# A change to a kernel

A Trainium2 kernel in raw Bass. Each change is traced through the code before it is run; then its result is given, and at the end why.

## The inputs

From the reference program:

~~~python
D_MODEL = 2048
BATCH = 1
SEQ = 256
DEPTH = 2
DEC_BATCH = 8
DEC_SEQ = 1
PAST_LEN = 2048
PAGE_SIZE = 128
N_EVEN = (DEPTH + 1) // 2
N_ODD = DEPTH // 2
N_HEADS = 16
HEAD_DIM = 96
KV_HEADS = 4
HPG = N_HEADS // KV_HEADS
ATT_W = N_HEADS * HEAD_DIM
KVW = 2 * KV_HEADS * HEAD_DIM
CMP_BLOCK = 32
SEL_BLOCK = 64
SEL_RATIO = SEL_BLOCK // CMP_BLOCK
TOP_K = 16
WINDOW = 512
SEL_QBLK = 32
WIN_QBLK = 128
ROPE_THETA = 10000.0
SCALE = HEAD_DIM ** -0.5
FORCE = 1e9
NEG = -1e30
CONV_CH = D_MODEL // 4
CONV_W = 31
POOL_CH = D_MODEL // 4
POOL_WINDOWS = (2, 4, 8, 16)
POOL_GROUPS = len(POOL_WINDOWS)
POOL_GC = POOL_CH // POOL_GROUPS
POOL_STATE = max(POOL_WINDOWS) - 1
SGU_CH = D_MODEL - POOL_CH
SGU_GROUPS = 4
SGU_GC = SGU_CH // SGU_GROUPS
CHUNK = 128
D_FF = 4 * D_MODEL
ALPHA = (2 * DEPTH) ** 0.25
BETA = (8 * DEPTH) ** -0.25
LN_EPS = 1e-5
EVEN_IN = ATT_W + 3 * KVW + 3 * N_HEADS + 2 * CONV_CH
EVEN_CAT = ATT_W + CONV_CH
ODD_IN = POOL_CH + 2 * SGU_CH
~~~

The reference program's inputs, by name, type and shape:

~~~text
x_prompt: float32 [1, 256, 2048]
x_sample: float32 [8, 1, 2048]
cache_cmp_kv: float32 [1, 160, 128, 2, 4, 96]
cache_sel_kv: float32 [1, 160, 128, 2, 4, 96]
cache_win_kv: float32 [1, 8, 512, 2, 4, 96]
state_conv: float32 [1, 8, 30, 512]
state_pool: float32 [1, 8, 15, 512]
page_table: int32 [8, 16]
w_in_even: float32 [1, 2048, 4912]
w_out_even: float32 [1, 2048, 2048]
cmp_pe_k: float32 [1, 32, 96]
cmp_pe_v: float32 [1, 32, 96]
cmp_w_k: float32 [1, 96, 96]
cmp_w_v: float32 [1, 96, 96]
conv_w: float32 [1, 31, 512]
conv_b: float32 [1, 512]
conv_ln_g: float32 [1, 512]
conv_ln_b: float32 [1, 512]
w_in_odd: float32 [1, 2048, 3584]
w_out_odd: float32 [1, 2048, 2048]
pool_w: float32 [1, 4, 128, 128]
pool_scale: float32 [1, 512]
sgu_ln_g: float32 [1, 1536]
sgu_ln_b: float32 [1, 1536]
sgu_w: float32 [1, 4, 128, 128]
sgu_b: float32 [1, 4, 128]
mlp_w1: float32 [2, 2048, 8192]
mlp_w2: float32 [2, 8192, 2048]
ln_mix_g: float32 [2, 2048]
ln_mix_b: float32 [2, 2048]
ln_ffn_g: float32 [2, 2048]
ln_ffn_b: float32 [2, 2048]
~~~

## The kernel

This version passes the check below. Parts that the changes do not touch are left out, as marked.

~~~python
import numpy as np
import concourse.bass as bass
from concourse import mybir
from concourse.alu_op_type import AluOpType as ALU
from contextlib import ExitStack
from collections import namedtuple
from itertools import islice
F32 = mybir.dt.float32
F32R = mybir.dt.float32r
I32 = mybir.dt.int32
ACT = mybir.ActivationFunctionType
AX = mybir.AxisListType
D = 2048
SEQ = 256
NB = 8
NT = SEQ + NB
KT = D // 128
# ... lines 18 to 28 left out
EPS = 1e-5
# ... lines 30 to 32 left out
G_EIN, G_EOUT, G_MLP0, G_OIN, G_OOUT, G_MLP1, G_END = 0, 10, 14, 46, 53, 57, 89
# ... lines 34 to 58 left out
def build(nc, io):
    with ExitStack() as ctx:
        base = nc.sbuf_base + (-nc.sbuf_base) % 32
        room = (nc.sbuf_usable_end - base) // 128 * 128 - 128
        ctx.enter_context(nc.sbuf_tensor("whole_buffer", [128, room // 4], F32))
        class Region:
            def __init__(self, start, end):
                self.next, self.end, self.at = start, end, {}
            def __call__(self, name, shape, dt=F32):
                size = 4
                for n in shape[1:]:
                    size *= n
                self.at[name] = self.next
                self.next += size + (-size) % 32
                assert self.next <= self.end, (name, "over by", self.next - self.end)
                return nc.alloc_sbuf_tensor_at(name, shape, dt, offset=base + self.at[name])
# ... lines 75 to 78 left out
        stage = new("stage", [128, 4, NT])
# ... lines 80 to 97 left out
        a_yacc, a_sq = new.at["yacc"], new.at["sq"]
# ... lines 99 to 153 left out
        c2 = Region(region_c, region_b)
# ... lines 155 to 157 left out
        ktp = c2("ktp", [HD, 2, 2, SEQ])
# ... lines 159 to 165 left out
        def part(i):
            g, kind, sub = i // 6, i // 3 % 2, i % 3
            return g, kind, min(sub, 1), (0, 0, 2)[sub], (4, 2, 2)[sub]
        def k_landed(u):
            return 16 * sum(1 if v < 8 else 2 for v in range(u % 4, u + 1, 4))
        def v_landed(u):
            return 16 * sum(1 if v < 8 else 2 for v in range(u % 5, u + 1, 5))
        o = Region(region_a, a_yacc)
        pext = o("pext", [128, 4, 15 + SEQ])
# ... lines 175 to 190 stand in the diff
        pd = o("pd", [128, 4, NT])
        w1s = o("w1s", [128, SEQ + 15])
        psa = ctx.enter_context(nc.psum_tensor("psa", [128, 4, 512], F32))
        psm = ctx.enter_context(nc.psum_tensor("psm", [128, 4, 512], F32))
        s = Semaphores(*[ctx.enter_context(nc.semaphore(n)) for n in SEMS])
        raw = [s.raw0, s.raw1, s.raw2, s.raw3]
        pg = [s.pg0, s.pg1, s.pg2, s.pg3]
        kin = [s.k0, s.k1, s.k2, s.k3]
# ... lines 199 to 201 left out
        def C(name, lo=0, hi=None, parts=128):
            return const[0:parts, OFF[name] + lo:OFF[name] + (CONST[name] if hi is None else hi)]
        def Pm(name, lo=0, hi=None, parts=128):
            return param[0:parts, POFF[name] + lo:POFF[name] + (PARAM[name] if hi is None else hi)]
        ident = C("ident")
# ... lines 207 to 214 left out
        def _(sp):
            def weights(G, p):
                if not (isinstance(G, int) and G == 0):
                    sp.wait_ge(s.lo_ready, 4 * G + p - 3)
                sp.dma_start(wraw[:, p, :], io.w[bass.ds(G, 1), p].rearrange("a q n -> q (a n)")).then_inc(raw[p], 16)
            def pages(j, r):
                ids = [sp.value_load(ptab[0:1, bass.ds(j * PAGES + 2 * r + q, 1)], min_val=0, max_val=io.cmp.shape[0] - 1)
# ... lines 222 to 244 left out
            for u in range(40):
# ... lines 246 to 253 left out
                for q in range(2):
                    i = page_id(r, 4 * c + q)
                    sp.dma_start(kbuf[:, u % 4, q, :], io.selk[bass.ds(i, 1)].rearrange("a d n -> d (a n)")).then_inc(kin[u % 4], 16)
            for u in range(40):
# ... lines 258 to 265 left out
                for q in range(2):
                    i = page_id(r, 4 * c + q)
                    sp.dma_start(vbuf[:, u % 5, q, :], io.selv[bass.ds(i, 1)].rearrange("a q n -> q (a n)")).then_inc(vin[u % 5], 16)
# ... lines 269 to 282 left out
        def _(pool):
# ... lines 284 to 291 left out
            for n in range(4):
                m = 5 if n < 2 else 4
                pool.dma_start(bass.AP(io.o_kv_s.tensor, 128 * n, [[3 * KVW, NB], [512, m], [1, 128]]),
                               tsam[32 * n + 24:32 * n + 32, 3:3 + m, :]).then_inc(s.stored, 16)
            pool.wait_ge(s.rope_done, 1)
            pool.dma_start(io.o_rot[0], rows[:, 2, :]).then_inc(s.stored, 16)
            pool.dma_start(io.o_rot[1], rows[:, 3, :]).then_inc(s.stored, 16)
            pool.wait_ge(s.bank_done, 4 * G_EOUT)
            pool.dma_start(tri[:].rearrange("p a b -> p (a b)"), io.tri).then_inc(s.tri_in, 16)
            for u in range(8, 40):
                if u == 20:
                    pool.wait_ge(s.glu_done, 8)
                    pool.dma_start(io.o_conv_p, uext[:, :, SEQ:SEQ + CONV_W - 1]).then_inc(s.stored, 16)
                    pool.dma_start(io.o_conv_s, usx[:].rearrange("p c b w -> p (c b w)")).then_inc(s.stored, 16)
                pool.wait_ge(s.k_used, u - 3)
                for q in (2, 3):
                    at = PAGES * (u % 8) + 4 * (u // 8 - 1) + q
                    i = pool.value_load(ptab[0:1, at:at + 1], min_val=0, max_val=io.cmp.shape[0] - 1)
                    pool.dma_start(kbuf[:, u % 4, q, :], io.selk[bass.ds(i, 1)].rearrange("a d n -> d (a n)"))\
                        .then_inc(kin_p[u % 4], 16)
            for u in range(8, 40):
                pool.wait_ge(s.v_used, u - 4)
                for q in (2, 3):
                    at = PAGES * ((u - 8) // 4) + 4 * (u % 4) + q
                    i = pool.value_load(ptab[0:1, at:at + 1], min_val=0, max_val=io.cmp.shape[0] - 1)
                    pool.dma_start(vbuf[:, u % 5, q, :], io.selv[bass.ds(i, 1)].rearrange("a q n -> q (a n)"))\
# ... lines 318 to 321 left out
            for r in range(NB):
                pool.wait_ge(s.bank_done, 4 * (G_MLP0 + 1 + 3 * r))
                pool.dma_start(io.o_win[r], io.win[r, 1:512]).then_inc(s.win_out, 16)
            pool.wait_ge(s.x_ready, 64)
            nc.gpsimd.memset(pext[:, :, 0:15], 0.0).then_inc(s.padded, 1)
            pool.dma_start(psx[:].rearrange("p c b w -> p (c b w)"), io.stpool).then_inc(s.pool_in, 16)
            pool.wait_ge(s.z_tot, 2)
            pool.dma_start(wst[:].rearrange("p g i -> p (g i)"), io.sguw).then_inc(s.odd_in, 16)
# ... lines 330 to 345 stand in the diff
            mm = nc.tensor.matmul
            def group(G, hi, lo, xbase=None, hooks=None, w=NT):
                nt = tiles(G)
                for p in range(4):
                    pe.wait_ge(s.lo_ready, 4 * G + p + 1)
                    if xbase is not None:
                        pe.wait_ge(xbase[0], min(xbase[1] + 4 * (p + 1), xbase[2]) if len(xbase) > 2 else xbase[1] + 4 * (p + 1))
                    for n in range(nt):
                        if p == 0 and not (isinstance(G, int) and G == 0):
                            pe.wait_ge(s.bank_free, 4 * G - 3 + n)
                        for kk in range(4):
# ... lines 357 to 360 left out
                            mm(out, wh, hi[:, k, 0:w], start=(k == 0), stop=False)
                            mm(out, wh, lo[:, k, 0:w], start=False, stop=False)
                            last = mm(out, wl, hi[:, k, 0:w], start=False, stop=(k == KT - 1))
                        if p == 3:
                            last.then_inc(s.bank_done, 1 if n < nt - 1 else 5 - nt)
                        elif n == nt - 1:
# ... lines 367 to 369 left out
            def t_pair(j, half):
                pe.wait_ge(s.bank_free, 4 * j)
                if not (isinstance(j, int) and j == 1 and half == 0):
                    pe.wait_ge(s.tok_copied, 2 * j - 2 + half)
                for n in range(2):
                    for t in range(2):
                        last = nc.tensor.transpose(psm[:, 0, (2 * n + t) * 128:(2 * n + t + 1) * 128],
                                                   stage[:, 2 * half + n, 128 * t:128 * t + 128], ident)
# ... lines 378 to 420 left out
            def gates():
# ... lines 422 to 425 left out
                mm(psm[0:32, 0, 96:144], hg[0:48, 4, NT - 32:NT], ident[0:48, 0:48], start=True, stop=True).then_inc(s.gate_tr, 1)
# ... lines 427 to 454 left out
            def last_hooks(p, n):
# ... lines 456 to 463 left out
                if p == 3 and n == 3:
                    pe.wait_ge(s.rows_copied, 1)
                    nc.tensor.transpose(psm[0:HD, 0, 256:384], rows[:, 0, :], ident).then_inc(s.q_tr, 1)
            group(8, xhi, xlo, None, last_hooks)
            def query_hooks(p, n):
                if n < 2:
                    return
                if p == 0:
# ... lines 472 to 474 left out
                    nc.tensor.transpose(psm[0:HD, 0, 128:256], rows[:, 1, :], ident).then_inc(s.q_tr, 1)
# ... lines 476 to 483 left out
                if p == 3:
                    pe.wait_ge(s.lift_done, 1)
                    pe.wait_ge(s.rows_copied, 1)
                    mm(psm[:, 1, 0:NCB], C("gsum"), plift[:], start=True, stop=True).then_inc(s.cmp_gs, 1)
                    nc.tensor.transpose(psm[:, 2, 0:128], pcx[:], ident).then_inc(s.pc_tr, 1)
# ... lines 489 to 630 left out
            for g in range(KVH):
                for t in range(2):
                    if g or t:
                        pe.wait_ge(s.o_read, 2 * g + t)
                    mm(psm[:, 2, 0:KW], pct[32 * g:32 * g + 32, t, :], cvblk[32 * g:32 * g + 32, :], start=True, stop=True).then_inc(s.pv_mm, 1)
# ... lines 636 to 718 left out
            for k in range(12):
                if k >= 2:
                    pe.wait_ge(s.cat_src, k - 1)
# ... lines 722 to 730 left out
            def shift_hook(L):
                def hook(p, n):
                    if p == 0 and n == 3:
                        pe.wait_ge(s.z_sum, L + 1)
                        mm(psm[:, 0, 0:NT], ones, s1[:], start=True, stop=True).then_inc(s.z_mean, 1)
                return hook
            def total_hook(L):
                def hook(p, n):
                    if p == 1 and n == 1:
                        pe.wait_ge(s.z_part, L + 1)
                        mm(psm[:, 0, 0:NT], ones, s1[:], start=True, stop=True)
                        mm(psm[:, 1, 0:NT], ones, s2[:], start=True, stop=True).then_inc(s.z_tot, 1)
                return hook
            def mean_hook(p, n):
                if p == 0 and n == 3:
                    pe.wait_ge(s.z_sum, 4)
                    mm(psm[:, 0, 0:NT], ones, s1[:], start=True, stop=True).then_inc(s.z_mean, 1)
            def norm():
# ... lines 749 to 754 left out
                mm(psm[:, 1, 0:NT], ones, sq[:, KT - 1, :], start=False, stop=True).then_inc(s.z_tot, 1)
# ... lines 756 to 779 left out
                    norm()
            group(G_EOUT, xhi, xlo, (s.x_ready, 20, 32))
            group(G_EOUT + 1, xhi, xlo)
            group(G_EOUT + 2, xhi, xlo, None, shift_hook(0))
            group(G_EOUT + 3, xhi, xlo)
            mlp(G_MLP0, 1, 32, 1)
            group(G_OIN, xhi, xlo, (s.x_ready, 48), total_hook(1), WX)
            group(G_OIN + 1, xhi, xlo, None, None, WX)
# ... lines 788 to 832 stand in the diff
            group(G_OIN + 6, xhi, xlo, None, mix_hook, WX)
            group(G_OOUT, xhi, xlo, (s.x_ready, 64))
            group(G_OOUT + 1, xhi, xlo)
            group(G_OOUT + 2, xhi, xlo, None, shift_hook(2))
            group(G_OOUT + 3, xhi, xlo)
            mlp(G_MLP1, 3, 80, 65)
        @block.scalar
        def _(act):
            A = nc.scalar.activation
            def split(G, p):
                act.wait_ge(raw[p], 16 * (G + 1))
                if not (isinstance(G, int) and G == 0 and p < 2):
                    if p == 0:
                        act.wait_ge(s.piece_done, 3 * G)
                    elif p == 1:
                        act.wait_ge(s.bank_done, 4 * G)
                    else:
                        act.wait_ge(s.piece_done, 3 * G + p - 1)
                A(whi[:, p % 2, :], wraw[:, p, :], ACT.Copy).then_inc(s.hi_ready, 1)
            def root(n, v):
                act.wait_ge(s.std_in, n)
                A(v, v, ACT.Sqrt).then_inc(s.std_out, 1)
# ... lines 855 to 860 left out
            for q in range(4):
                act.wait_ge(s.x_in, 16)
                A(xhi[:, 4 * q:4 * q + 4, 0:NT], x[:, 4 * q:4 * q + 4, :], ACT.Copy).then_inc(s.x_hi, 1)
            split(0, 0)
            def page_out(j):
# ... lines 866 to 868 left out
                A(psumv[:, bass.ds(j, 1), :], psm[:, 2, 0:KW].rearrange("p (a n) -> p a n", a=1), ACT.Copy).then_inc(s.act_step, 1)
                A(psums[:], psm[:, 2, 0:KW], ACT.Copy).then_inc(s.pg_evac, 1)
            def stage_group(G, nt=4):
                for n in range(nt):
# ... lines 873 to 876 left out
                    A(stage[:, n, :], psa[:, n, 0:NT], ACT.Copy).then_inc(s.bank_free, 1)
# ... lines 878 to 883 left out
            def ts_copy(j):
                act.wait_ge(s.ts_ready, j)
                A(tsam[:, bass.ds(j - 1, 1), :], psm[:, 1, 0:128].rearrange("p (a n) -> p a n", a=1), ACT.Copy).then_inc(s.ts_copied, 1)
# ... lines 887 to 906 left out
            def glu_a(n, bank, G):
                act.wait_ge(s.bank_done, 4 * G + bank + 1)
                A(uext[:, n, CONV_W - 1:], psa[:, bank, 0:SEQ], ACT.Copy).then_inc(s.act_step, 1)
# ... lines 910 to 918 left out
            A(tg[:], psm[0:32, 0, 96:144], ACT.Copy).then_inc(s.gate_copied, 1)
            A(gt[:].rearrange("p t n -> p (t n)"), psm[:, 0, 0:96], ACT.Copy).then_inc(s.gate_copied, 1)
# ... lines 921 to 923 left out
            A(rows[:, 0, :], psm[:, 2, 0:HD], ACT.Copy).then_inc(s.act_step, 1)
            A(sg[:, 0:3], psm[:, 0, 144:147], ACT.Copy).then_inc(s.act_step, 1)
            A(rows[:, 1:6, :].rearrange("p a d -> p (a d)"), psm[:, 2, 0:480], ACT.Copy).then_inc(s.rows_copied, 1)
# ... lines 927 to 931 left out
            A(qtr[:], psm[0:HD, 0, 256:384], ACT.Copy).then_inc(s.qt_copied, 1)
# ... lines 933 to 940 left out
            A(bass.AP(pflat.tensor, pflat.offset, [list(pflat.ap[0]), [32, KVH], [132, NB], [1, 4]]),
              psm[:, 2, 0:128].rearrange("p (g a b) -> p g a b", g=KVH, b=4), ACT.Copy).then_inc(s.pc_copied, 1)
            act.wait_ge(s.pk_mm, 1)
            A(sump[:], psm[0:HD, 3, 0:32], ACT.Copy).then_inc(s.act_step, 1)
# ... lines 945 to 949 left out
            def flip_copy(dst, parts=128, cols=512):
                n = flips["n"]
                act.wait_ge(s.t_mm, n + 1)
                A(dst, psm[0:parts, n % 2, 0:cols], ACT.Copy).then_inc(s.t_cp, 1)
# ... lines 954 to 963 left out
            A(ckp[:], psm[0:HD, 2, 0:32], ACT.Copy).then_inc(s.pk_copied2, 1)
# ... lines 965 to 968 left out
            for r in range(NB):
                if r == 0:
                    act.wait_ge(s.ov_mm, 1)
                    A(ovr[:], psm[:, 3, 0:HD], ACT.Copy).then_inc(s.ov_copied, 1)
                if r == 1:
                    act.wait_ge(s.ov_tr, 1)
                    A(ocs, psm[0:HD, 3, 128:256], ACT.Copy).then_inc(s.ov_turned, 1)
                if r == 2:
                    act.wait_ge(s.ocmp_mm, 1)
                    A(ocf[:], psm[:, 3, 256:256 + HD], ACT.Copy).then_inc(s.ocmp_copied, 1)
# ... lines 979 to 989 left out
            for i in range(25):
# ... lines 991 to 1029 left out
                if i == 14:
                    for n in range(4):
                        act.wait_ge(s.conv_y, n + 1)
                        A(hg[:, n, :], stage[:, n, :], ACT.Square).then_inc(s.conv_sq, 1)
                if i == 16:
                    root(1, rstd[:])
                if i == 17:
                    for n in range(4):
                        act.wait_ge(s.conv_y, 4 + n + 1)
                        A(hg[:, n, :], stage[:, n, :], ACT.Sigmoid).then_inc(s.conv_sig, 1)
            def cat_high(i, k):
                act.wait_ge(s.cat_src, i + 1)
                A(xhi[:, k, 0:NT], stage[:, i % 4, :], ACT.Copy).then_inc(s.cat_hi, 1)
            act.wait_ge(s.o_row, 1)
            act.wait_ge(s.conv_z, 1)
            for i in range(4):
                A(xhi[:, 12 + i, 0:NT], stage[:, i, :], ACT.Copy).then_inc(s.cat_hi, 1)
# ... lines 1047 to 1052 left out
            def residual(i, src, scale):
                act.wait_ge(s.x_in, 32)
                A(yacc[:, 4 * i:4 * i + 4, :], src[:, 4 * i:4 * i + 4, :], ACT.Copy, scale=scale).then_inc(s.y_init, 1)
            def first_groups(G0, n, scale):
                later(G0)
                act.wait_ge(s.stored, 16 * n)
                for i in range(4):
                    residual(i, x, scale)
                split(G0 + 1, 0)
                split(G0 + 1, 1)
                later(G0 + 1)
                split(G0 + 2, 0)
                split(G0 + 2, 1)
# ... lines 1066 to 1068 left out
            def fold(L):
                G2 = (G_MLP0, G_OIN, G_MLP1)[L] - 2
                G3, Gn = G2 + 1, G2 + 2
                def high(k0):
                    act.wait_ge(s.z_cent, 4 * L + 4)
                    for k in range(k0, k0 + 4):
                        A(xhi[:, k, 0:NT], yacc[:, k, :], ACT.Identity, scale=gain(L, k)).then_inc(s.z_hi, 1)
                later(G2)
                A(xhi[:, :, NT:NT + 2], Pm("ln", 32 * L, 32 * L + 32).rearrange("p (a k) -> p k a", a=2), ACT.Copy).then_inc(s.z_edge, 1)
# ... lines 1078 to 1111 left out
            def norm(G):
# ... lines 1113 to 1120 left out
                for k0, m in CHUNKS:
                    for k in range(k0, k0 + m):
                        act.wait_ge(s.ln_norm, k0 + m)
                        A(x[:, k, :], yacc[:, k, :], ACT.Identity, scale=gain(3, k),
                          bias=Pm("ln", 96 + 16 + k, 96 + 17 + k)).then_inc(s.ln_x, 1)
# ... lines 1126 to 1133 left out
            def hidden(G, g, m, hb, first=None):
                later_with(G, first)
                split(G + 1, 0)
                for n in range(4):
# ... lines 1138 to 1140 left out
                    A(stage[:, n, :], stage[:, n, :], ACT.Relu, bias=gb[:, n, 1:2]).then_inc(s.relu_done, 1)
                    act.wait_ge(s.relu_done, hb + 4 * m + n)
                    A(stage[:, n, :], stage[:, n, :], ACT.Square).then_inc(s.sq_done, 1)
                    act.wait_ge(s.sq_done, hb + 4 * m + n)
                    A(hhi[:, bass.ds(4 * g + n, 1), :], stage[:, n:n + 1, :], ACT.Copy).then_inc(s.hh_done, 1)
# ... lines 1146 to 1172 left out
            spread_root(1, G_OIN)
            split(G_OIN + 1, 0)
            act.wait_ge(s.pool_in, 16)
            act.wait_ge(s.padded, 2)
            for n in range(4):
                if n == 1:
                    split(G_OIN + 1, 1)
                act.wait_ge(s.ev_done, 64 + n + 1)
                A(pext[:, n, 15:], stage[:, n, 0:SEQ], ACT.Identity, bias=gb[:, n, 1:2]).then_inc(s.act_step, 1)
# ... lines 1182 to 1193 stand in the diff
                    act.wait_ge(s.piece_done, 3 * (G_OIN + 6) + p + 1)
                else:
                    act.wait_ge(s.bank_done, 4 * G_OOUT)
# ... lines 1197 to 1226 stand in the diff
        def _(dve):
            V = nc.vector
            steps = {"n": 0, "roots": 0}
            def inverse_root(ins, v):
                steps["roots"] += 1
                ins.then_inc(s.std_in, 1)
                dve.wait_ge(s.std_out, steps["roots"])
                step(V.reciprocal(v, v))
            def step(ins):
                steps["n"] += 1
                ins.then_inc(s.dve_step, 1)
                dve.wait_ge(s.dve_step, steps["n"])
            def split(G, p):
                dve.wait_ge(s.hi_ready, 4 * G + p + 1)
                V.tensor_tensor(wlo[:, p % 2, :], wraw[:, p, :], whi[:, p % 2, :].bitcast(F32), ALU.subtract).then_inc(s.lo_ready, 1)
# ... lines 1242 to 1253 left out
            def tok_copy(j, half):
                dve.wait_ge(s.tok_pair, 2 * j - 1 + half)
                dst = tok[:, :, bass.ds((j - 1) * 512 + 256 * half, 256)].rearrange("p t (n c) -> p n t c", n=2)
                V.tensor_copy(dst, psm[:, 0, :].rearrange("p (n t c) -> p n t c", n=2, t=2)).then_inc(s.tok_copied, 1)
            V.memset(st[:], 0.0).then_inc(s.hid_ready, 1)
            for q in range(4):
                dve.wait_ge(s.x_hi, q + 1)
                V.tensor_tensor(xlo[:, 4 * q:4 * q + 4, 0:NT], x[:, 4 * q:4 * q + 4, :], xhi[:, 4 * q:4 * q + 4, 0:NT].bitcast(F32),
                                ALU.subtract).then_inc(s.x_ready, 4)
# ... lines 1263 to 1324 left out
            turn = [bc(C(n).rearrange("p (a d) -> p a d", a=1), 128, 3, 48) for n in ("coss", "sins")]
# ... lines 1326 to 1341 left out
            V.tensor_scalar(pcmp[:], pcmp[:], st[:, 0:1], None, ALU.subtract).then_inc(s.cmp_p, 1)
# ... lines 1343 to 1353 left out
            for t in range(2):
                ins = V.tensor_tensor(cprod[:, t, :].rearrange("p (a g d) -> p a g d", a=2, g=KVH),
# ... lines 1356 to 1394 left out
            for n in range(4):
                V.tensor_tensor(uext[:, n, CONV_W - 1:], uext[:, n, CONV_W - 1:], hg[:, n, 0:SEQ], ALU.mult).then_inc(s.glu_done, 1)
                V.tensor_tensor(usx[:, n, :, CONV_W - 1], unew[:, n, :], hg[:, n, SEQ:NT], ALU.mult).then_inc(s.glu_done, 1)
# ... lines 1398 to 1405 left out
            def taps(m):
                for w, n in islice(tap_order, m):
# ... lines 1408 to 1410 left out
                    else:
                        ins = V.scalar_tensor_tensor(stage[:, n, 0:SEQ], uext[:, n, w:w + SEQ], tap, stage[:, n, 0:SEQ],
# ... lines 1413 to 1417 left out
            def bank_out(c):
                dve.wait_ge(s.k_used, 8 * c + 8)
                if c == 0:
# ... lines 1421 to 1425 left out
                    V.tensor_scalar(st[:, 3:4], st[:, 2:3], st[:, 9:10], None, ALU.subtract).then_inc(s.win_ready, 1)
# ... lines 1427 to 1445 left out
            for t in range(2):
                ins = V.scalar_tensor_tensor(pc[:, t], psa[:, 3, 128 * t:128 * t + 128].rearrange("p (m n) -> p m n", n=8), SCALE,
# ... lines 1448 to 1459 left out
            for t in range(2):
                ins = V.tensor_tensor(pc[:, t], pc[:, t],
# ... lines 1462 to 1502 left out
            def collect(i):
# ... lines 1504 to 1516 left out
                ins = V.tensor_tensor(dst, dst, otmp[:, 0:w], ALU.add)
# ... lines 1518 to 1539 left out
            for i in range(26):
# ... lines 1541 to 1574 left out
                if i == 18:
                    for n in range(4):
                        dve.wait_ge(s.conv_sig, n + 1)
                        ins = V.tensor_tensor(stage[:, n, :], stage[:, n, :], hg[:, n, :], ALU.mult)
# ... lines 1579 to 1607 left out
            def group_sum(i, first, done):
                pair = sq[:, 14:16, :]
                step(V.tensor_tensor(pair, yacc[:, 4 * i:4 * i + 2, :], yacc[:, 4 * i + 2:4 * i + 4, :], ALU.add))
                if first:
                    ins = V.tensor_tensor(s1[:], sq[:, 14, :], sq[:, 15, :], ALU.add)
                else:
                    step(V.tensor_tensor(sq[:, 14, :], sq[:, 14, :], sq[:, 15, :], ALU.add))
                    ins = V.tensor_tensor(s1[:], s1[:], sq[:, 14, :], ALU.add)
# ... lines 1616 to 1619 left out
            def fold(G0, L, y):
# ... lines 1621 to 1633 left out
                for i in range(4):
                    v = yacc[:, 4 * i:4 * i + 4, :]
                    V.tensor_tensor(v, v, along(mean, 4), ALU.subtract).then_inc(s.z_cent, 1)
# ... lines 1637 to 1649 left out
                def low(k0):
                    for k in range(k0, k0 + 4):
                        dve.wait_ge(s.z_hi, KT * L + k + 1)
                        V.scalar_tensor_tensor(xlo[:, k, 0:NT], yacc[:, k, :], Pm("ln", 32 * L + k, 32 * L + k + 1),
                                               xhi[:, k, 0:NT].bitcast(F32), ALU.mult, ALU.subtract).then_inc(s.x_ready, 1)
# ... lines 1655 to 1686 left out
            def evict(G, n, count):
# ... lines 1688 to 1690 left out
                V.scalar_tensor_tensor(stage[:, n, :], mean[:], gb[:, n, 0:1], psa[:, n, 0:NT], ALU.mult, ALU.add).then_inc(s.bank_free, 1)
                dve.wait_ge(s.bank_free, 4 * G + n + 1)
                V.tensor_tensor(stage[:, n, :], stage[:, n, :], rstd[:], ALU.mult).then_inc(s.ev_done, 1)
# ... lines 1694 to 1697 left out
            def final_groups(G0, y):
# ... lines 1699 to 1710 left out
                def center(i):
                    v = yacc[:, 4 * i:4 * i + 4, :]
                    V.tensor_tensor(v, v, along(mean, 4), ALU.subtract).then_inc(s.z_cent, 1)
# ... lines 1714 to 1763 left out
            def hidden(G, g, m, hb, first=None):
# ... lines 1765 to 1771 left out
                for n in range(4):
                    dve.wait_ge(s.hh_done, hb + 4 * m + n)
                    V.tensor_tensor(hlo[:, bass.ds(4 * g + n, 1), :], stage[:, n:n + 1, :],
                                    hhi[:, bass.ds(4 * g + n, 1), :].bitcast(F32), ALU.subtract).then_inc(s.hid_ready, 1)
# ... lines 1776 to 1802 left out
            def odd_evict(g):
                for n in range(4):
                    if g >= 1:
                        dve.wait_ge(s.od_done, 4 * (g - 1) + n + 1)
                    evict(G_OIN + g, n, 64 + 4 * g + n + 1)
            W = SEQ + 15
            def pool_sums(g):
                w = 2 << g
                src, n = pext[:, g, :], 1
                for lev in range(g + 1):
                    dst = (w1s, w2s)[lev % 2]
                    lo = 2 * n - 1
                    step(V.tensor_tensor(dst[:, lo:W], src[:, lo:W], src[:, lo - n:W - n], ALU.add))
                    src, n = dst, 2 * n
                step(V.tensor_tensor(pd[:, g, 0:16], src[:, 15:31], C("poolr", 16 * g, 16 * g + 16), ALU.mult))
                V.tensor_tensor(pd[:, g, 0:16], pd[:, g, 0:16], pext[:, g, 15:31], ALU.subtract)
                V.scalar_tensor_tensor(pd[:, g, 16:SEQ], src[:, 31:W], 1.0 / w, pext[:, g, 31:W], ALU.mult, ALU.subtract)
# ... lines 1820 to 1857 stand in the diff
                                ALU.subtract).then_inc(s.x_ready, 4)
            def odd_evict(g, n):
# ... lines 1860 to 1877 stand in the diff
            for g in range(1, 5):
                G = G_OIN + g
                split(G, 2)
                whole(1, g - 1)
# ... lines 1882 to 1934 stand in the diff
_KV = 3 * KVW
def host_constants():
    c = np.zeros((128, NCONST), np.float32)
    def put(name, a):
        c[:, OFF[name]:OFF[name] + CONST[name]] = np.asarray(a, np.float32).reshape(-1, CONST[name])
    i = np.arange(128)
    put("ident", np.eye(128))
# ... lines 1942 to 1946 left out
    half = HD // 2
    inv = np.power(np.float32(10000.0), -np.arange(half, dtype=np.float32) / np.float32(half)).astype(np.float32)
# ... lines 1949 to 1953 left out
    put("coss", np.broadcast_to(np.cos(angs), (128, half)))
    put("sins", np.broadcast_to(np.sin(angs), (128, half)))
# ... lines 1956 to 2014 left out
    ins = dict(
        w=np.concatenate(groups, 0),
        x=tokens.T.reshape(KT, 128, NT).transpose(1, 0, 2).reshape(128, KT * NT),
        const=const, tri=tri, param=par,
        pe=np.tile(np.concatenate([v["cmp_pe_k"][0], v["cmp_pe_v"][0]], 1), (4, 1)),
        ptab=v["page_table"].reshape(1, NB * PAGES),
# ... lines 2021 to 2033 left out
    ins = {k: np.ascontiguousarray(a) for k, a in ins.items()}
# ... lines 2035 to 2041 left out
    io = namedtuple("Arrays", list(dram))(**dram)
# ... lines 2043 to 2059 left out
~~~

## The check

Each version is built for the chip and then run in the instruction-level simulator with its race detector on. The run must end, and the outputs must be finite and agree with the reference within bounds. A version can fail by a data race, a semaphore race, a deadlock, NaN or inf, wrong values, a read of memory that it has not written, or a refusal by the build. The simulator fills memory that was never written with NaN and refuses most reads of bytes that still belong to an earlier tile. The race detector takes semaphore waits and drains, with what follows from them, as order. Queue order serves between TensorE's matmuls and transposes, except in the row-tile case below; on another engine it does not order a compute instruction's write after an earlier compute instruction's read, whatever the distance. It also counts as data races, when nothing orders them, two engines on one PSUM bank and 32-partition quadrant, reads included; two matmuls from different row tiles of one tiling mode into one bank and quadrant; and two Pool instructions in which different Q7 cores both read or both write the same 16 partitions, the cores being counted from each operand's start partition. A wait on an engine's compute instruction covers its earlier compute instructions. Most reads of SBUF or PSUM bytes last written under another tensor's name are refused, padding included.

## Change 1, to the kernel above

~~~diff
--- before.py
+++ after.py
@@ -175,16 +175,18 @@
         psx = o("psx", [128, 4, NB, 16])
         ub = o("ub", [128, 12, NT])
         vtok = o("vtok", [128, 2, 1536])
-        bst = o("bst", [128, 12, 8])
+        bst = o("bst", [128, 9, 8])
         ws0 = o("ws0", [128, 4])
         w3s = o("w3s", [128, NB])
         w2s = o("w2s", [128, SEQ + 15])
         o = Region(a_yacc, a_sq)
+        mixb = o("mixb", [128, 12, NT])
+        o = Region(a_sq, room)
         lng = o("lng", [128, 1536])
         lnb = o("lnb", [128, 1536])
-        o = Region(a_sq, room)
-        mixb = o("mixb", [128, 12, NT])
-        vsam = o("vsam", [NB, 1536])
+        lngs = o("lngs", [128, 384])
+        lnbs = o("lnbs", [128, 384])
+        vsam = o("vsam", [128, 384])
         wst = o("wst", [128, 4, 128])
         sgub = o("sgub", [128, 4, 128])
         pw = o("pw", [128, 4, 128])
@@ -330,16 +332,19 @@
             pool.dma_start(sgub[:].rearrange("p g i -> p (g i)"), bass.AP(io.sgub.tensor, 0, [[0, 128], [1, 512]])).then_inc(s.odd_in, 16)
             pool.dma_start(pw[:].rearrange("p g i -> p (g i)"), io.poolw).then_inc(s.odd_in, 16)
             pool.dma_start(ws0[:], io.sguw0).then_inc(s.odd_in, 16)
-            pool.wait_ge(s.x_fin, KT)
-            pool.dma_start(lng[:], bass.AP(io.sgulg.tensor, 0, [[0, 128], [1, 1536]])).then_inc(s.pool_in, 16)
-            pool.dma_start(lnb[:], bass.AP(io.sgulb.tensor, 0, [[0, 128], [1, 1536]])).then_inc(s.pool_in, 16)
+            pool.dma_start(lng[:], bass.AP(io.sgulg.tensor, 0, [[0, 128], [1, 1536]])).then_inc(s.odd_in, 16)
+            pool.dma_start(lnb[:], bass.AP(io.sgulb.tensor, 0, [[0, 128], [1, 1536]])).then_inc(s.odd_in, 16)
+            for j in range(4):
+                pool.dma_start(lngs[32 * j:32 * j + 32, :], bass.AP(io.sgulg.tensor, 384 * j, [[0, 32], [1, 384]])).then_inc(s.odd_in, 16)
+                pool.dma_start(lnbs[32 * j:32 * j + 32, :], bass.AP(io.sgulb.tensor, 384 * j, [[0, 32], [1, 384]])).then_inc(s.odd_in, 16)
             pool.wait_ge(s.od_done, 4)
             pool.dma_start(io.o_pool_p, pext[:, :, SEQ:SEQ + 15]).then_inc(s.stored, 16)
             pool.dma_start(io.o_pool_s, psx[:].rearrange("p c b w -> p (c b w)")).then_inc(s.stored, 16)
             pool.wait_ge(s.vn_done, 1)
             pool.dma_start(io.o_vn_p, vtok[:, 1, :]).then_inc(s.stored, 16)
-            pool.dma_start(io.o_vn_s, vsam[:]).then_inc(s.stored, 16)
-            pool.wait_ge(s.stored, 16 * 12)
+            for j in range(4):
+                pool.dma_start(io.o_vn_s[:, 384 * j:384 * j + 384], vsam[32 * j + 24:32 * j + 32, :]).then_inc(s.stored, 16)
+            pool.wait_ge(s.stored, 16 * 15)
             pool.wait_ge(s.win_out, 16 * NB)
         @block.tensor
         def _(pe):
@@ -788,45 +793,47 @@
             def v_rows(n, half):
                 pe.wait_ge(s.od_done, 4 * (2 + n))
                 if n and not half:
-                    pe.wait_ge(s.vcopied, 3 * n)
+                    pe.wait_ge(s.vcopied, 2 * n)
                 for i in range(2):
                     for t in range(2):
                         last = nc.tensor.transpose(psm[:, half, (2 * i + t) * 128:(2 * i + t + 1) * 128],
                                                    stage[:, 2 * half + i, 128 * t:128 * t + 128], ident)
-                last.then_inc(s.vtr, 1)
                 if half:
                     for i in range(4):
-                        last = nc.tensor.transpose(psm[0:NB, 2, 128 * i:128 * i + 128], stage[:, i, SEQ:NT], ident)
-                    last.then_inc(s.vtr, 1)
+                        j, c = (4 * n + i) // 3, 128 * ((4 * n + i) % 3)
+                        last = mm(psm[32 * j:32 * j + 32, 2, c:c + 128], stage[:, i, NT - 32:NT], ident, start=True, stop=True)
+                last.then_inc(s.vtr, 1)
             def v_hook(n):
                 return lambda p, c: v_rows(n, p) if c == 3 and p < 2 else None
             def pool_hook(p, c):
                 if p == 0 and c == 3:
                     pe.wait_ge(s.pool_d, 4)
-                    pe.wait_ge(s.vcopied, 9)
+                    pe.wait_ge(s.vcopied, 7)
                     for g in range(4):
                         last = mm(psm[:, g, 0:NT], pw[:, g, :], pd[:, g, :], start=True, stop=True)
                     last.then_inc(s.pool_mm, 1)
-            def mixing(n):
-                if n >= 2:
-                    pe.wait_ge(s.mix_ev, n - 1)
-                for t in range(2):
-                    last = mm(psm[:, n % 2, 128 * t:128 * t + 128], vtok[:, t, 128 * n:128 * n + 128], wst[:, n // 3, :],
-                              start=True, stop=True)
+            def mixing(i):
+                if i >= 3:
+                    pe.wait_ge(s.mix_ev, 2 * i - 4)
+                for n in (2 * i, 2 * i + 1):
+                    for t in range(2):
+                        c = 256 * (n % 2) + 128 * t
+                        last = mm(psm[:, (0, 1, 3)[i % 3], c:c + 128], vtok[:, t, 128 * n:128 * n + 128], wst[:, n // 3, :],
+                                  start=True, stop=True)
                 last.then_inc(s.mix_mm, 1)
             def mix_hook(p, c):
-                i = 4 * (p - 2) + c
-                if not 0 <= i < 6:
-                    return
-                if i == 0:
+                if (p, c) == (0, 1):
                     pe.wait_ge(s.wst_done, 1)
                     pe.wait_ge(s.vn_done, 1)
                     pe.wait_ge(s.cat_src, 16)
                     for n in range(12):
-                        last = nc.tensor.transpose(psm[:, 2, 8 * n:8 * n + 8], vsam[:, 128 * n:128 * n + 128], ident[0:NB, 0:NB])
+                        r = 32 * (n // 3) + 24
+                        last = mm(psm[:, 2, 8 * n:8 * n + 8], vsam[:, 128 * (n % 3):128 * (n % 3) + 128], ident[:, r:r + 8],
+                                  start=True, stop=True)
                     last.then_inc(s.sgs_tr, 1)
-                mixing(2 * i)
-                mixing(2 * i + 1)
+                if (p, c) in MIX_AT:
+                    mixing(MIX_AT.index((p, c)))
+            MIX_AT = ((0, 1), (0, 2), (0, 3), (1, 2), (1, 3), (2, 2))
             for n in range(3):
                 group(G_OIN + 2 + n, xhi, xlo, None, v_hook(n), WX)
             group(G_OIN + 5, xhi, xlo, None, pool_hook, WX)
@@ -1182,12 +1189,9 @@
                 A(psx[:, n, :, 15:16], stage[:, n, SEQ:NT].rearrange("p (b a) -> p b a", a=1), ACT.Identity, bias=gb[:, n, 1:2])\
                     .then_inc(s.od_done, 1)
             def v_copy(n, half):
-                act.wait_ge(s.vtr, 3 * n + half + 1)
+                act.wait_ge(s.vtr, 2 * n + half + 1)
                 A(vtok[:, :, 512 * n + 256 * half:512 * n + 256 * half + 256].rearrange("p t (n c) -> p n t c", n=2),
                   psm[:, half, :].rearrange("p (n t c) -> p n t c", n=2, t=2), ACT.Copy).then_inc(s.vcopied, 1)
-                if half:
-                    act.wait_ge(s.vtr, 3 * n + 3)
-                    A(vsam[:, 512 * n:512 * n + 512], psm[0:NB, 2, :], ACT.Copy).then_inc(s.vcopied, 1)
             def cat_high(p, src, k0):
                 act.wait_ge(s.cat_src, 12 + 4 * p + 4)
                 if p < 3:
@@ -1197,30 +1201,40 @@
                 A(xhi[:, 4 * p:4 * p + 4, 0:NT], src[:, k0:k0 + 4, :], ACT.Copy).then_inc(s.cat_hi, 4)
             for g in range(1, 7):
                 G = G_OIN + g
+                if g == 4:
+                    root(4, bst[:, 0:4, 7])
+                if g == 5:
+                    root(5, bst[:, 4:9, 7])
                 split(G, 2)
                 if 2 <= g < 5:
                     v_copy(g - 2, 0)
                 if g == 5:
-                    root(4, bst[:, 0:8, 7])
-                    root(5, bst[0:NB, 8:12, 7])
+                    act.wait_ge(s.pool_mm, 1)
+                    for i in range(4):
+                        A(pd[:, i, :], psm[:, i, 0:NT], ACT.Identity, scale=Pm("psc", i, i + 1)).then_inc(s.cat_src, 1)
                 if g == 6:
                     cat_high(0, pd, 0)
                 split(G, 3)
                 if 2 <= g < 5:
                     v_copy(g - 2, 1)
+                if g == 4:
+                    A(vsam[:], psm[:, 2, 0:384], ACT.Copy).then_inc(s.vcopied, 1)
                 if g < 5:
                     whole(1, g - 1, x, s.x_fin)
+                if g == 6:
+                    cat_high(1, mixb, 0)
                 split(G + 1, 0)
+                if g == 6:
+                    cat_high(2, mixb, 4)
                 for n in range(4):
                     if n == 1:
                         split(G + 1, 1)
                     act.wait_ge(s.ev_done, 64 + 4 * g + n + 1)
                     dst = ub[:, 4 * (g - 4) + n, :] if g >= 4 else stage[:, n, :]
                     A(dst, stage[:, n, :], ACT.Gelu_apprx_tanh, bias=gb[:, n, 1:2]).then_inc(s.od_done, 1)
-            for p in range(1, 4):
-                cat_high(p, mixb, 4 * p - 4)
+            cat_high(3, mixb, 8)
             act.wait_ge(s.x_ready, 80)
-            first_groups(G_OOUT, 12, 1.0)
+            first_groups(G_OOUT, 15, 1.0)
             fold(2)
             mlp(G_MLP1, 3, 65)
         @block.vector
@@ -1820,38 +1834,40 @@
                 step(V.reduce_sum(w3s[:], psx[:, g, :, 16 - w:16], AX.X))
                 V.scalar_tensor_tensor(pd[:, g, SEQ:NT], w3s[:], 1.0 / w, psx[:, g, :, 15], ALU.mult, ALU.subtract)\
                     .then_inc(s.pool_d, 1)
-            def v_part(i):
-                n = 128 if i < 8 else NB
-                v = vtok[:, i // 4, 384 * (i % 4):384 * (i % 4) + 384] if i < 8 else vsam[:, 384 * (i - 8):384 * (i - 8) + 384]
-                return n, v
-            def v_stats(part):
-                for i in (part, 4 + part, 8 + part):
-                    n, v = v_part(i)
-                    ins = V.bn_stats(bst[0:n, i, 0:6], v)
+            def v_part(part, t):
+                return vtok[:, t, 384 * part:384 * part + 384] if part < 4 else vsam[:]
+            def v_stats(*parts):
+                blocks = [(part, t) for part in parts for t in range(2 if part < 4 else 1)]
+                for part, t in blocks:
+                    ins = V.bn_stats(bst[:, 2 * part + t, 0:6], v_part(part, t))
                 step(ins)
-                for i in (part, 4 + part, 8 + part):
-                    n, v = v_part(i)
-                    ins = V.bn_aggr(bst[0:n, i, 6:8], bst[0:n, i, 0:6])
+                for part, t in blocks:
+                    ins = V.bn_aggr(bst[:, 2 * part + t, 6:8], bst[:, 2 * part + t, 0:6])
                 step(ins)
-            def v_norm(i):
-                n, v = v_part(i)
-                c = 384 * (i % 4)
-                step(V.scalar_tensor_tensor(v, v, bst[0:n, i, 6:7], lng[0:n, c:c + 384], ALU.subtract, ALU.mult))
-                return V.scalar_tensor_tensor(v, v, bst[0:n, i, 7:8], lnb[0:n, c:c + 384], ALU.mult, ALU.add)
+            def v_roots(lo, hi):
+                steps["roots"] += 1
+                V.tensor_scalar(bst[:, lo:hi, 7], bst[:, lo:hi, 7], EPS, None, ALU.add).then_inc(s.std_in, 1)
+            def v_inverse(lo, hi):
+                dve.wait_ge(s.std_out, steps["roots"])
+                step(V.reciprocal(bst[:, lo:hi, 7], bst[:, lo:hi, 7]))
+            def v_norm(part, t):
+                v, i, c = v_part(part, t), 2 * part + t, 384 * part
+                g, b = (lng[:, c:c + 384], lnb[:, c:c + 384]) if part < 4 else (lngs[:], lnbs[:])
+                step(V.scalar_tensor_tensor(v, v, bst[:, i, 6:7], g, ALU.subtract, ALU.mult))
+                return V.scalar_tensor_tensor(v, v, bst[:, i, 7:8], b, ALU.mult, ALU.add)
             def mix_out(n):
-                if n == 0:
-                    dve.wait_ge(s.sgs_tr, 1)
-                dve.wait_ge(s.mix_mm, n + 1)
+                dve.wait_ge(s.mix_mm, n // 2 + 1)
                 g = n // 3
                 V.tensor_scalar(mixb[:, n, SEQ:NT], psm[:, 2, 8 * n:8 * n + 8], ws0[:, g:g + 1], sgub[:, g, 0:1], ALU.mult, ALU.add)
+                c = 256 * (n % 2)
                 V.tensor_tensor(mixb[:, n, 0:SEQ].rearrange("p (t c) -> p t c", t=2),
-                                psm[:, n % 2, 0:SEQ].rearrange("p (t c) -> p t c", t=2),
+                                psm[:, (0, 1, 3)[n // 2 % 3], c:c + SEQ].rearrange("p (t c) -> p t c", t=2),
                                 bc(sgub[:, g:g + 1, :], 128, 2, 128), ALU.add).then_inc(s.mix_ev, 1)
             def gate(p):
-                for n in range(4 * p - 4, 4 * p):
-                    dve.wait_ge(s.mix_ev, n + 1)
-                    dve.wait_ge(s.od_done, 16 + n + 1)
-                    V.tensor_tensor(mixb[:, n, :], mixb[:, n, :], ub[:, n, :], ALU.mult).then_inc(s.cat_src, 1)
+                dve.wait_ge(s.mix_ev, 4 * p)
+                dve.wait_ge(s.od_done, 16 + 4 * p)
+                n = 4 * p - 4
+                V.tensor_tensor(mixb[:, n:n + 4, :], mixb[:, n:n + 4, :], ub[:, n:n + 4, :], ALU.mult).then_inc(s.cat_src, 4)
             def cat_lows(p, src, k0):
                 dve.wait_ge(s.cat_hi, 16 + 4 * p + 4)
                 V.tensor_tensor(xlo[:, 4 * p:4 * p + 4, 0:NT], src[:, k0:k0 + 4, :], xhi[:, 4 * p:4 * p + 4, 0:NT].bitcast(F32),
@@ -1860,18 +1876,18 @@
                 if g >= 1:
                     dve.wait_ge(s.od_done, 4 * (g - 1) + n + 1)
                 if 2 <= g < 5:
-                    dve.wait_ge(s.vtr, 3 * (g - 1))
+                    dve.wait_ge(s.vtr, 2 * (g - 1))
                 evict(G_OIN + g, n, 64 + 4 * g + n + 1)
             def turn(g):
                 for n in range(4):
                     if n == 1:
                         split(G_OIN + g + 1, 0)
                     odd_evict(g, n)
-                split(G_OIN + g + 1, 1)
             spread_root(1, G_OIN)
             turn(0)
+            split(G_OIN + 1, 1)
             dve.wait_ge(s.od_done, 4)
-            dve.wait_ge(s.odd_in, 64)
+            dve.wait_ge(s.odd_in, 224)
             V.tensor_tensor(wst[:], wst[:], bc(C("tril").rearrange("p (a n) -> p a n", a=1), 128, 4, 128), ALU.mult)\
                 .then_inc(s.wst_done, 1)
             pool_sums(0)
@@ -1882,53 +1898,55 @@
                 split(G, 3)
                 if g == 1:
                     pool_sums(1)
-                elif g >= 3:
-                    dve.wait_ge(s.vcopied, 3 * (g - 2))
-                    v_stats(g - 3)
+                elif g < 4:
+                    dve.wait_ge(s.vcopied, 2 * (g - 1))
+                    v_stats(g - 2)
+                    if g == 3:
+                        v_roots(0, 4)
+                else:
+                    dve.wait_ge(s.vcopied, 7)
+                    v_stats(2, 3, 4)
+                    v_roots(4, 9)
                 turn(g)
+                split(G + 1, 1)
                 if g < 3:
                     pool_sums(g + 1)
-            dve.wait_ge(s.vcopied, 9)
-            v_stats(2)
-            v_stats(3)
+                elif g == 3:
+                    v_inverse(0, 4)
+                    v_norm(0, 0)
+                    v_norm(0, 1)
+            v_inverse(4, 9)
+            v_norm(1, 0)
+            v_norm(1, 1)
             split(G_OIN + 5, 2)
-            for n, lo, hi in ((128, 0, 8), (NB, 8, 12)):
-                inverse_root(V.tensor_scalar(bst[0:n, lo:hi, 7], bst[0:n, lo:hi, 7], EPS, None, ALU.add), bst[0:n, lo:hi, 7])
-            dve.wait_ge(s.pool_in, 48)
-            for i in range(4):
-                v_norm(i)
+            v_norm(2, 0)
+            v_norm(2, 1)
+            v_norm(3, 0)
             split(G_OIN + 5, 3)
-            dve.wait_ge(s.pool_mm, 1)
-            for g in range(4):
-                V.tensor_scalar(pd[:, g, :], psm[:, g, 0:NT], Pm("psc", g, g + 1), None, ALU.mult).then_inc(s.cat_src, 1)
-            for i in range(4, 6):
-                v_norm(i)
+            v_norm(3, 1)
+            v_norm(4, 0).then_inc(s.vn_done, 1)
             turn(5)
-            for i in range(6, 12):
-                ins = v_norm(i)
-            ins.then_inc(s.vn_done, 1)
+            split(G_OIN + 6, 1)
+            dve.wait_ge(s.x_fin, KT)
+            dve.wait_ge(s.sgs_tr, 1)
+            for n in range(6):
+                mix_out(n)
             split(G_OIN + 6, 2)
             cat_lows(0, pd, 0)
-            mix_out(0)
-            mix_out(1)
+            gate(1)
+            mix_out(6)
+            mix_out(7)
             split(G_OIN + 6, 3)
-            for n in range(2, 8):
-                mix_out(n)
-            split(G_OOUT, 0)
-            odd_evict(6, 0)
+            gate(2)
             mix_out(8)
             mix_out(9)
-            odd_evict(6, 1)
+            turn(6)
+            cat_lows(1, mixb, 0)
+            split(G_OOUT, 1)
             mix_out(10)
             mix_out(11)
-            odd_evict(6, 2)
-            odd_evict(6, 3)
-            split(G_OOUT, 1)
-            gate(1)
-            cat_lows(1, mixb, 0)
-            gate(2)
+            gate(3)
             cat_lows(2, mixb, 4)
-            gate(3)
             cat_lows(3, mixb, 8)
             fold(G_OOUT, 2, 3)
             mlp(G_MLP1, 3, 65, 4)
~~~

### Trace

1. Hunks in order.
 - Layout: `bst` becomes [128,9,8]; `mixb` moves to the `yacc` bytes; `lng`, `lnb`, new `lngs`, `lnbs` and `vsam` [128,384] go to `a_sq` onward, with `wst`, `sgub`, `pw` behind them.
 - Pool: the gain and bias loads move behind `z_tot` and count on `odd_in`; `o_vn_s` becomes four DMAs; the `stored` total is 15.
 - PE: `v_rows` packs the sample rows into bank 2 by quadrant; `vtr` and `vcopied` are renumbered; `mixing` takes pairs over banks 0, 1, 3; `MIX_AT` is new.
 - ACT: roots 4 and 5 move, the `pd` scaling arrives, one `vsam` copy, `cat_high` is spread out.
 - DVE: stats, roots, norms, mixes and gates are reordered; `odd_in` is 224.

2. Space. `mixb` is 12*264*4 = 12672 bytes in the `yacc` region, which holds 16*264*4 = 16896. From `a_sq`, the old front was 12672+6144 = 18816 bytes. The new one is 6144*2+1536*3 = 16896. `bst` shrinks. No overflow.

3. Who last used the `a_sq` bytes before the `lng` DMA? The pool queue passes `pool.wait_ge(s.z_tot, 2)`, raised by `total_hook(1)` after `pe.wait_ge(s.z_part, L + 1)`, so the printed sums of squares have ended. The bodies of `spread_root` and the DVE `whole` are left out; a scratch use of `sq` there would matter, but no printed line shows one. Fold 2 reuses `sq` only after ACT passes `x_ready` 80, which follows the last `v_norm` on DVE.

4. `odd_in`: wst, sgub, pw, ws0, lng, lnb make 6 DMAs and the loop adds 8. 14*16 = 224, the full total, so no partial count can satisfy `dve.wait_ge(s.odd_in, 224)`. `pool_in` keeps one DMA and the wait for 16; the wait for 48 is gone. `stored` rises from 12 to 15 with three more DMAs, and both printed waits follow.

5. Sample rows. `stage[:, i, NT-32:NT]` holds 24 prefill tokens, then 8 samples. With k=4n+i, j=k//3, c=128*(k%3): k=0 gives j0,c0; k=3 gives j1,c0; k=7 gives j2,c128; k=11 gives j3,c256. All four quadrants and 384 columns are written before `A(vsam[:], psm[:, 2, 0:384]...)`. Outputs start at 0/32/64/96, which the Trainium skill's TensorE page allows as column tiles; K is 128, so no row tiles differ. Each matmul is a whole group with start=True; the PSUM page says that clears bits, not data, so earlier columns survive.

6. `vtr`: each `v_rows` now adds one, 6 in all. ACT waits 2n+half+1: 1, 2, ..., 6. DVE evict g=2,3,4 waits 2, 4, 6, so `stage` is not overwritten before both transposes and the sample matmuls. PE for n=1 waits `vcopied` 2 and for n=2 waits 4, freeing banks 0 and 1. `pool_hook` waits 7 (6 plus `vsam`), freeing bank 2.

7. Stats. g=2 waits 2 copies: columns 0-511 cover part 0 (0-383). g=3 waits 4: 0-1023 cover part 1 (384-767). g=4 waits 7: parts 2, 3 and `vsam`. Indices 2*part+t are 0..8. Could g=4 wait in a cycle? ACT's copies need PE pieces 0 and 1 of that group, whose lows DVE issued in `turn(3)` and `split(G + 1, 1)`. No cycle.

8. Roots. `v_roots(0, 4)` makes root 4 at g=3 before `turn(3)`; ACT runs `root(4, ...)` at the top of g=4, after its g=3 GELUs, which `turn(3)` feeds. DVE's `v_inverse(0, 4)` comes after `turn(3)`. Root 5 has the same shape at g=4/5. The second `v_stats` writes entries 4..8, disjoint from root 4's 0..3. The later root number stays 6.

9. Norms. `v_norm(0, *)` writes columns 0-383 while ACT may still copy 1024-1535: disjoint. `lngs[32j:...]` carries the gain of group j, matching row block j of `vsam`, and the filler prefill rows are also given finite gains. Each first op is a `step`; PE and the DMAs wait on `vn_done`, on the last norm, which covers the earlier ones.

10. Pool scaling on ACT. It waits `pool_mm` 1, raised in group G_OIN+5 at (0,3), where `pool_d` 4 was reached at g=2. It adds 4 to `cat_src`, 12 to 16. Can gate increments of DVE meet the wait for 16? `gate(1)` follows `dve.wait_ge(s.sgs_tr, 1)`, itself after PE's `cat_src` 16. Ordered. `cat_high(0)` also waits 16 before reading `pd`.

11. Mixing. `MIX_AT` is bound before `group(G_OIN + 6, ...)` calls the hook. The sample transpose picks row r=32*(n//3)+24 through `ident[:, r:r+8]`; n=0 gives 24, n=11 gives 120. Every row of `vsam` is finite, so the zero products add nothing. Banks: i=0,1,2 take 0,1,3; i=3 waits `mix_ev` 2, i=4 waits 4, i=5 waits 6, exactly both outputs of i-3. Bank 2 is not written after `sgs_tr`. `mix_out(n)` waits n//2+1 and reads half 256*(n%2). No bank meeting.

12. `mixb` over `yacc`. DVE first waits `x_fin` 16, ACT's reads of `yacc` through g=4. At the end ACT rewrites `yacc` in `residual`; its own read in `cat_high(3, mixb, 8)` is followed by `cat_hi` 32, `cat_lows(3)`, `x_ready` 80, and ACT waits that. Both readers are closed. All 264 columns of each `mixb` row are written before a gate.

13. Last group for deadlock. DVE runs mix 0-5 with `mix_mm` up to 3, all at p=0, whose lows and banks are free after `turn(5)`. Then split(6,2), `cat_lows(0)` needs ACT's `cat_high(0)` (piece p=0). `gate(1)` gives `cat_src` 20. Mix 6,7 need (1,2), whose low was issued. ACT split(6,3) needs p=1 done, where i=3,4 need `mix_ev` 2 and 4; the value is 6. `gate(2)` gives 24 before `turn(6)`, so ACT's `cat_high(1)`, split(G_OOUT,0) and `cat_high(2)` proceed. Mixing 5 at (2,2) needs 6. `cat_lows(1)` waits 24 on `cat_hi`; `gate(3)` waits `od_done` 28, fed by `turn(6)`; `cat_high(3)` waits `cat_src` 28. It drains. Splits stay in order 0,1,2,3 on DVE and ACT.

14. Weighing: no fault was found in the printed lines. The riskiest new access is the early `lng`/`lnb` load over `sq`, closed by `pool.wait_ge(s.z_tot, 2)` except for the unprinted helper bodies. Next is `mixb` over `yacc`, closed by `x_fin` and `x_ready` 80. The forecast is a pass.

Verdict before the run: it passes the check (chance of passing: 82 in 100).

### Result

The version passed the check.

## Why change 1 passed

A near version failed with a semaphore race:

~~~text
SemaphoreRace: Activation (I-16709) waits for semaphore $232 pool_in >= 16, which can be met by Pool (I-4621) (incremented it to 16) and also by Pool (I-4636) (incremented it to 176): on hardware the wait may pass after either.
~~~

From that version to this one:

~~~diff
--- before.py
+++ after.py
@@ -333,9 +333,9 @@
             pool.dma_start(pw[:].rearrange("p g i -> p (g i)"), io.poolw).then_inc(s.odd_in, 16)
             pool.dma_start(ws0[:], io.sguw0).then_inc(s.odd_in, 16)
-            pool.dma_start(lng[:], bass.AP(io.sgulg.tensor, 0, [[0, 128], [1, 1536]])).then_inc(s.pool_in, 16)
-            pool.dma_start(lnb[:], bass.AP(io.sgulb.tensor, 0, [[0, 128], [1, 1536]])).then_inc(s.pool_in, 16)
+            pool.dma_start(lng[:], bass.AP(io.sgulg.tensor, 0, [[0, 128], [1, 1536]])).then_inc(s.odd_in, 16)
+            pool.dma_start(lnb[:], bass.AP(io.sgulb.tensor, 0, [[0, 128], [1, 1536]])).then_inc(s.odd_in, 16)
             for j in range(4):
-                pool.dma_start(lngs[32 * j:32 * j + 32, :], bass.AP(io.sgulg.tensor, 384 * j, [[0, 32], [1, 384]])).then_inc(s.pool_in, 16)
-                pool.dma_start(lnbs[32 * j:32 * j + 32, :], bass.AP(io.sgulb.tensor, 384 * j, [[0, 32], [1, 384]])).then_inc(s.pool_in, 16)
+                pool.dma_start(lngs[32 * j:32 * j + 32, :], bass.AP(io.sgulg.tensor, 384 * j, [[0, 32], [1, 384]])).then_inc(s.odd_in, 16)
+                pool.dma_start(lnbs[32 * j:32 * j + 32, :], bass.AP(io.sgulb.tensor, 384 * j, [[0, 32], [1, 384]])).then_inc(s.odd_in, 16)
             pool.wait_ge(s.od_done, 4)
             pool.dma_start(io.o_pool_p, pext[:, :, SEQ:SEQ + 15]).then_inc(s.stored, 16)
@@ -1888,5 +1888,5 @@
             split(G_OIN + 1, 1)
             dve.wait_ge(s.od_done, 4)
-            dve.wait_ge(s.odd_in, 64)
+            dve.wait_ge(s.odd_in, 224)
             V.tensor_tensor(wst[:], wst[:], bc(C("tril").rearrange("p (a n) -> p a n", a=1), 128, 4, 128), ALU.mult)\
                 .then_inc(s.wst_done, 1)
@@ -1914,5 +1914,4 @@
                 elif g == 3:
                     v_inverse(0, 4)
-                    dve.wait_ge(s.pool_in, 176)
                     v_norm(0, 0)
                     v_norm(0, 1)
~~~

The easiest place to break is the early gain and bias load. In the kernel before the change, `lng` and `lnb` also counted on `pool_in`. There `pool.wait_ge(s.x_fin, KT)` held them back, and ACT passes `s.x_fin` to `whole(1, g - 1, x, s.x_fin)` only after its own `act.wait_ge(s.pool_in, 16)`. The change removes that hold, so ten loads can be in flight beside the `psx` load.

The near version counted all ten on `pool_in`. With `psx` they total 11 * 16 = 176, the message's second value. I-4621 is likely the `psx` DMA and I-4636 the last `lnbs` DMA. ACT's wait for 16 could then pass before `psx` had landed.

Here `psx` is the only printed DMA on `pool_in`. The ten loads join `wst`, `sgub`, `pw` and `ws0` on `odd_in`, and `dve.wait_ge(s.odd_in, 224)` asks for all 14 * 16, so no subset can meet it. It also precedes every `v_norm`, which lets the near version's wait for 176 go.

The rule comes from the message. The Trainium skill's DMA page agrees: DMAs sharing a semaphore can fill an earlier one's count. The near version on a chip: not run.

The trace in hindsight. The forecast was right. Step 4 decided it: 6 + 8 = 14 loads, 14 * 16 = 224, and `pool_in` left with one DMA. It did not say why the removed `x_fin` wait had mattered to that semaphore. One detail of step 8 is false: `v_stats` is called three times, and it is the third call, `v_stats(2, 3, 4)`, that writes entries 4..8, while the second, `v_stats(1)`, writes 2 and 3, before `v_roots(0, 4)` in DVE order. Its conclusion stands. Step 3 rested on the left-out bodies of `spread_root` and `whole`; the pass settles that, in the simulator, no read or write of `sq` conflicts with the early `lng` and `lnb` loads. Step 8's "The later root number stays 6" rests on left-out lines too. The pass also bears out, in the simulator, the bank and deadlock counts of steps 11 and 13.

To carry over. When DMAs are issued earlier by removing a wait, check every semaphore they share with another DMA: a wait for less than the full total of loads that can be in flight together can be met by the wrong ones.
